# A change to a kernel

A Trainium2 kernel in Tile. Each change is traced through the code before it is run; then its result is given, and at the end why.

## The inputs

From the reference program:

~~~python
D_MODEL = 2048
BATCH = 1
SEQ = 512
DEPTH = 2
N_MIXERS = 2
N_FOX = (DEPTH + 1) // 2
N_RWKV = DEPTH // 2
FOX_HEAD_DIM = 64
FOX_HEADS = D_MODEL // FOX_HEAD_DIM
Q_BLOCK = 128
RWKV_HEAD_DIM = 64
RWKV_HEADS = D_MODEL // RWKV_HEAD_DIM
DECAY_LORA = max(32, int(round(1.8 * math.sqrt(D_MODEL) / 32)) * 32)
ICLR_LORA = max(32, int(round(1.8 * math.sqrt(D_MODEL) / 32)) * 32)
VRES_LORA = max(32, int(round(1.3 * math.sqrt(D_MODEL) / 32)) * 32)
N_SHIFT_MIX = 6
NORM_EPS = 1e-6
LNX_EPS = 64e-5
kernel_name = "fox_rwkv7_interleaved_adaln_trunk"
_drawn_inputs = setup_inputs
def setup_inputs(seed: int = 0) -> dict:
    key = jax.random.key(seed)
    ks = iter(jax.random.split(key, 40))
    D, H = D_MODEL, FOX_HEADS
    def nrm(shape, scale):
        return jax.random.normal(next(ks), shape, jnp.float32) * scale
    def uni(shape, lo, hi):
        return jax.random.uniform(next(ks), shape, jnp.float32, minval=lo, maxval=hi)
    return {
        "x": nrm((BATCH, SEQ, D), 1.0),
        "c": nrm((BATCH, D), 1.0),
        "norm_w": 1.0 + nrm((DEPTH, D), 0.02),
        "w_mod": nrm((DEPTH, D, 3 * D), D ** -0.5),
        "b_mod": nrm((DEPTH, 3 * D), 0.02),
        "fox_w_in": nrm((N_FOX, D, 4 * D + H), D ** -0.5),
        "fox_b_f": uni((N_FOX, H), 1.0, 4.0),
        "fox_q_norm_w": 1.0 + nrm((N_FOX, FOX_HEAD_DIM), 0.02),
        "fox_k_norm_w": 1.0 + nrm((N_FOX, FOX_HEAD_DIM), 0.02),
        "fox_w_out": nrm((N_FOX, D, D), D ** -0.5),
        "rwkv_mu": uni((N_RWKV, N_SHIFT_MIX, D), 0.0, 1.0),
        "rwkv_w_in": nrm((N_RWKV, 4, D, D), D ** -0.5),
        "rwkv_w0": uni((N_RWKV, D), -6.0, -1.0),
        "rwkv_w1": nrm((N_RWKV, D, DECAY_LORA), D ** -0.5),
        "rwkv_w2": nrm((N_RWKV, DECAY_LORA, D), 0.5 * DECAY_LORA ** -0.5),
        "rwkv_a0": nrm((N_RWKV, D), 0.1),
        "rwkv_a1": nrm((N_RWKV, D, ICLR_LORA), D ** -0.5),
        "rwkv_a2": nrm((N_RWKV, ICLR_LORA, D), 0.5 * ICLR_LORA ** -0.5),
        "rwkv_v0": nrm((N_RWKV, D), 0.1),
        "rwkv_v1": nrm((N_RWKV, D, VRES_LORA), D ** -0.5),
        "rwkv_v2": nrm((N_RWKV, VRES_LORA, D), 0.5 * VRES_LORA ** -0.5),
        "rwkv_k_k": 0.85 + nrm((N_RWKV, D), 0.02),
        "rwkv_k_a": 1.0 + nrm((N_RWKV, D), 0.02),
        "rwkv_r_k": nrm((N_RWKV, RWKV_HEADS, RWKV_HEAD_DIM), 0.1),
        "rwkv_lnx_w": 1.0 + nrm((N_RWKV, D), 0.02),
        "rwkv_lnx_b": nrm((N_RWKV, D), 0.02),
        "rwkv_w_out": nrm((N_RWKV, D, D), D ** -0.5),
    }
def setup_inputs(seed=0):
    import zlib
    import numpy as np
    out = dict(_drawn_inputs(seed))
    spreads = {}
    factors = {'norm_w': 3.114,
     'fox_q_norm_w': 8.0,
     'fox_k_norm_w': 8.0,
     'rwkv_a0': 3.169,
     'rwkv_v0': 2.924,
     'rwkv_lnx_w': 40.631,
     'rwkv_lnx_b': 39.123,
     'rwkv_k_k': 4.902,
     'rwkv_k_a': 2.676}
    for name, (base, spread) in spreads.items():
        noise = np.random.default_rng([zlib.crc32(name.encode()), seed]).standard_normal(out[name].shape)
        drawn = base * np.exp(spread * noise) if base else spread * noise
        out[name] = __import__('jax').numpy.asarray(drawn.astype(out[name].dtype))
    for name, factor in factors.items():
        out[name] = (out[name] * factor).astype(out[name].dtype)
    return out
~~~

## The kernel

This version passes the check below. Parts that the changes do not touch are left out, as marked.

~~~python
from contextlib import ExitStack, contextmanager
from heapq import heappop, heappush
import numpy as np
import concourse.bass as bass
import concourse.tile as tile
from concourse import mybir
from concourse.masks import make_identity
F = mybir.dt.float32
R = mybir.dt.float32r
AF = mybir.ActivationFunctionType
OP = mybir.AluOpType
AX = mybir.AxisListType
# ... lines 13 to 16 left out
D = 2048
KT = D // P
# ... lines 19 to 21 left out
C = 64
NCH = T // C
# ... lines 24 to 38 left out
def lay(x, c, norm_w, w_mod, b_mod, fox_w_in, fox_b_f, fox_q_norm_w, fox_k_norm_w,
# ... lines 40 to 49 left out
    st = [wi[:, 4 * D:]]
    for j in range(2):
        for i in range(3):
            st.append(wi[:, i * D + j * P:i * D + (j + 1) * P])
    o["wst0"] = ac(np.concatenate(st[:6], 1).reshape(KT, P, NS0))
# ... lines 55 to 89 left out
class Flow:
    def __init__(self):
        self.t, self.n, self.heap = 0, 0, []
    def start(self, at, task):
        self.n += 1
        heappush(self.heap, (at, self.n, task))
    def run(self):
        while self.heap and self.heap[0][0] <= self.t:
            at, _, task = heappop(self.heap)
            d = next(task, None)
            if d is not None:
                self.start(max(at, self.t - 0.8) + d, task)
    def drain(self):
        while self.heap:
            self.t = max(self.t, self.heap[0][0])
            self.run()
def body(ctx, tc, a, out, dbg=None, stop=0):
# ... lines 107 to 121 left out
    def psum(name, **tags):
# ... lines 123 to 126 left out
        assert sum(tags.values()) <= 8
# ... lines 128 to 166 left out
    for i, n in enumerate((2, 0, 5)):
# ... lines 168 to 222 left out
        for h in range(0, KT, WK):
            w = wload(src[:, h:h + WK, :], WK, P)
            for k in range(WK):
                mm3(o, w, k, A[h + k], h + k == 0, h + k == KT - 1)
        return o
    mdone = set()
    def mod_unit(mp, cb, l, part, t):
        for h in range(2):
            s = slice(h * D // 2, (h + 1) * D // 2)
            w = mp.tile([P, D // 2], F, tag="wm", name="wm", bufs=3)
            sp.dma_start(w, a["wmodT"][l, part * KT + t][:, s])
            yield 4.5
            dve.tensor_tensor_reduce(out=w, in0=w, in1=cb[:, s], scale=1.0, scalar=0.0,
                                     op0=OP.mult, op1=OP.add,
                                     accum_out=mraw[:, 3 * l + part - 2, 2 * t + h:2 * t + h + 1])
            mdone.add((l, part, t, h))
        m0, m1 = (mraw[:, 3 * l + part - 2, 2 * t + h:2 * t + h + 1] for h in range(2))
        b = vecs[:, V_BM + 3 * l + part, t:t + 1]
        if part == 1:
            b = bsc[:, l, t:t + 1]
        o = (shift, scale, gate)[part][:, l, t:t + 1]
        pool.tensor_scalar(o, m0, m1, b, op0=OP.add, op1=OP.add)
        if part == 1:
            pool.tensor_scalar(o, o, vecs[:, V_NW + l, t:t + 1], 1.0, op0=OP.mult, op1=OP.mult)
    def silu_c(mp):
        cb = mp.tile([P, D], F, name="cb", bufs=1)
        cs = mp.tile([P, KT], F, name="cs", bufs=1)
        i = act.activation(cs, vecs[:, V_C], AF.Silu)
        return cb, cs, i
    def table(name, after):
        with tc.issue_after(after.ins):
            i = act.preload_act_table_set(name)
        return tc.issue_after(i.ins)
    def rstd_of(q, src, e, ev, tag, refine=True, bufs=None):
        r = q.tile([P, T], F, tag=tag, name=tag, bufs=bufs)
        act.activation(r, src, AF.Ln, bias=e)
        act.activation(r, r, AF.Exp, scale=-0.5)
        if refine:
            u = q.tile([P, T], F, tag=tag + "u", name=tag + "u", bufs=1)
            dve.scalar_tensor_tensor(out=u, in0=src, scalar=ev, in1=r, op0=OP.add, op1=OP.mult)
            dve.scalar_tensor_tensor(out=u, in0=u, scalar=-0.5, in1=r, op0=OP.mult, op1=OP.mult)
            dve.scalar_tensor_tensor(out=r, in0=u, scalar=1.5, in1=r, op0=OP.add, op1=OP.mult)
        return r
    def load(q, src, tag, shape=(P, T), bufs=None):
        t = q.tile(list(shape), F, tag=tag, name=tag, bufs=bufs)
        sp.dma_start(t, src)
# ... lines 269 to 275 stand in the diff
                  for n, t in enumerate(tiles[i:i + 1 + (i in pairs)], i)]
            units += us[0][:PLEAD] if len(us) > 1 else us[0]
            for u, v in zip(us[0][PLEAD:], us[1] if len(us) > 1 else ()):
                units += [u, v]
            if len(us) > 1:
                units += us[1][KT - PLEAD:]
            i += len(us)
        starts = {}
        for i, k in units:
            starts.setdefault((i, k // WK), (i, k))
        parts = list(starts)
        ws, used = {}, set()
        def fetch(n):
            i, h = parts[n]
            raw = wp.tile([P, WK, P], F, tag="raw", name="raw", bufs=3)
            sp.dma_start(raw, tiles[i][0][:, h * WK:h * WK + WK, :])
            yield 4.5
            while n and parts[n - 1] not in ws or n > 3 and parts[n - 4] not in used:
                yield 0.2
            hi = wp.tile([P, WK, P], R, tag="whi", name="whi")
            lo = wp.tile([P, WK, P], R, tag="wlo", name="wlo")
            act_hi(hi, raw)
            yield 1
            dve.tensor_tensor(out=lo, in0=raw, in1=hi, op=OP.subtract)
            ws[parts[n]] = hi, lo
# ... lines 301 to 307 stand in the diff
            at.setdefault(starts[parts[n - 4]], []).append(fetch(n))
        last = {id(t[1]): i for i, t in enumerate(tiles)}
        banks, seen = {}, set()
        for i, k in units:
            src, acts, done, j = tiles[i][:4]
            first = i not in seen
            while first and i > 1 and i - 2 not in freed:
                fl.t += 0.2
                fl.run()
            if first:
                seen.add(i)
                banks[i] = bank("pj")
                at.setdefault((i, max(k, KT - lead)), []).append(ending(done(j, banks[i], i), i))
            for t in at.pop((i, k), ()):
                fl.start(fl.t, t)
            fl.run()
            while (id(acts), k) not in ready or (i, k // WK) not in ws:
                fl.t += 0.2
                fl.run()
            mm3(banks[i], ws[i, k // WK], k % WK, acts[k], first, k == KT - 1)
            if k % WK == WK - 1:
                used.add((i, k // WK))
            if last[id(acts)] == i:
                spent.add((id(acts), k))
            if k == KT - 1:
                ends.add(i)
    NZ = 9
    A = []
    act_pool("ap0", 16)
    psum("ps0", pj=2, ss=1, S=2, tr=2, pv=1)
    with ExitStack() as s0:
        lq = s0.enter_context(tc.tile_pool(name="lq", bufs=2, reuse_waits="tile"))
        cst, zst = ExitStack(), ExitStack()
        s0.callback(zst.close)
        s0.callback(cst.close)
        zq = zst.enter_context(tc.tile_pool(name="zs", bufs=1, side="right", reuse_waits="tile"))
        cbp = cst.enter_context(tc.tile_pool(name="cb", bufs=1, side="right", reuse_waits="tile"))
        zs = [zq.tile([P, T], F, name=f"zs{i}") for i in range(NZ)]
        with tc.tile_pool(name="st0", bufs=2, reuse_waits="tile") as q:
            for e in (pe, act, dve, sp):
                e.on = True
            xs, wms = [], []
            def xload(k):
                x = q.tile([P, T], F, tag=f"r{k}", name=f"x{k}", bufs=1)
                sp.dma_start(x, a["xT"][k])
                xs.append(x)
            def wm_load(n, parts=1):
                if n >= 2 * KT:
                    return
                w = q.tile([P, D], F, tag="wm", name="wm", bufs=3)
                m = D // parts
                for i in range(parts):
                    sp.dma_start(w[:, i * m:(i + 1) * m],
                                 a["wmodT"][0, (1 - n % 2) * KT + n // 2][:, i * m:(i + 1) * m])
                wms.append(w)
            def mod0(n, parts=1):
                if n >= 2 * KT:
                    return
                k, part, w, m = n // 2, 1 - n % 2, wms[n], D // parts
                acc = (bsc[:, 0, k:k + 1] if part else vecs[:, V_BM, k:k + 1])
                for i in range(parts):
                    s = slice(i * m, (i + 1) * m)
                    o = (scale if part else shift)[:, 0, k:k + 1] if i == parts - 1 else \
                        mraw[:, part, i:i + 1]
                    dve.tensor_tensor_reduce(out=w[:, s], in0=w[:, s], in1=cb[:, s], scale=1.0,
                                             scalar=acc, op0=OP.mult, op1=OP.add, accum_out=o)
                    acc = o
            rws, ws = {}, {}
            def w_load(k):
                if k < KT:
                    rws[k] = q.tile([P, 1, NS0], F, tag="raws", name="raw")
                    sp.dma_start(rws[k], a["wst0"][k:k + 1].rearrange("k p n -> p k n"))
            def w_hi(k):
                if k < KT:
                    hi = q.tile([P, 1, NS0], R, tag="whis", name="whi")
                    act_hi(hi, rws[k])
                    ws[k] = hi, q.tile([P, 1, NS0], R, tag="wlos", name="wlo")
            def operand(k):
                if k >= KT:
                    return
                xn = q.tile([P, T], F, tag="xn", name="xn")
                dve.scalar_tensor_tensor(out=xn, in0=xs[k], scalar=vecs[:, V_NW, k:k + 1],
                                         in1=rstd, op0=OP.mult, op1=OP.mult)
                act.activation(xn, xn, AF.Identity, scale=scale[:, 0, k:k + 1],
                               bias=shift[:, 0, k:k + 1])
                A.append(new_act(k))
                act_hi(A[k][0], xn)
                if k:
                    dve.tensor_tensor(out=ws[k][1], in0=rws[k], in1=ws[k][0], op=OP.subtract)
# ... lines 397 to 402 stand in the diff
                    j, g = zt[n]
                    zraw[n] = wp.tile([P, WK, P], F, tag="raw", name="raw", bufs=3)
                    sp.dma_start(zraw[n], a["wz"][j][:, g * WK:g * WK + WK, :])
            def z_split(n):
                if n < len(zt):
                    hi = wp.tile([P, WK, P], R, tag="whi", name="whi")
                    lo = wp.tile([P, WK, P], R, tag="wlo", name="wlo")
                    split(hi, lo, zraw.pop(n))
                    zw[n] = hi, lo
            def z_unit(n, i):
                j, g = zt[n]
                if i == 0:
                    zo[n] = bank("pj")
                mm3(zo[n], zw[n], i, A[g * WK + i], i == 0, i == WK - 1)
                if i == WK - 1:
                    zend.append(n)
            def zadds():
                while zend:
                    n = zend.pop(0)
                    j, g = zt[n]
                    if g == 0:
                        act.activation(zs[j], zo.pop(n), AF.Copy)
                    else:
                        dve.tensor_tensor(out=zs[j], in0=zs[j], in1=zo.pop(n), op=OP.add)
            cb, cs, i = silu_c(cbp)
            s0.enter_context(table("natural_log_exp_and_others", i))
            for k in range(8):
                xload(k)
            wm_load(0, 2)
            for k in range(8, KT):
                xload(k)
            wm_load(1, 2)
            w_load(0)
            wm_load(2)
            for n in range(2):
                z_load(n)
            for i in range(4):
                o = bank("tr")
                for n in range(4 * i, 4 * i + 4):
                    pe.matmul(o[:, n % 4 * P:(n % 4 + 1) * P],
                              cs[:, n:n + 1].broadcast_to([P, P]), ident, start=True, stop=True)
                act.activation(cb[:, i * T:(i + 1) * T], o, AF.Copy)
            ss = bank("ss")
            for k in range(KT):
                sq = q.tile([P, T], F, tag=("sq", "xn")[k % 2], name="sq")
# ... lines 448 to 464 left out
            dve.tensor_tensor(out=ws[0][1], in0=rws[0], in1=ws[0][0], op=OP.subtract)
            u = q.tile([P, T], F, tag="sq", name="rs0u")
            dve.scalar_tensor_tensor(out=u, in0=ss, scalar=1e-6, in1=rstd, op0=OP.add,
                                     op1=OP.mult)
            dve.scalar_tensor_tensor(out=u, in0=u, scalar=-0.5, in1=rstd, op0=OP.mult,
                                     op1=OP.mult)
            dve.scalar_tensor_tensor(out=rstd, in0=u, scalar=1.5, in1=rstd, op0=OP.add,
                                     op1=OP.mult)
            operand(0)
            w_load(1)
            wm_load(3)
            wm_load(4)
            act.activation(blkr, blk, AF.Copy)
            act.activation(centerr, center, AF.Copy)
            for n in range(2):
                z_split(n)
            z_load(2)
            z_load(3)
            mod0(2)
            mod0(3)
            st = [bank(t) for t in ("tr", "pv", "ss", "tr", "S", "S")]
            cols = [(0, P)] + [(32 + i * P, 32 + (i + 1) * P) for i in range(5)]
            nz = 2 * WK
            for k in range(KT):
                w_hi(k + 1)
                for part in range(3):
                    for o, (m0, m1) in list(zip(st, cols))[2 * part:2 * part + 2]:
                        mm3(o[0:m1 - m0, :], ws[k], 0, A[k], k == 0, k == KT - 1, m0, m1)
                    if k < WK:
                        if part:
                            z_unit(part - 1, k)
                    else:
                        for n in range(nz, nz + (2 + (part == 1) if k < 2 * WK else 3)):
                            z_unit(n // WK, n % WK)
                            if n % WK == 0:
                                z_split(n // WK + 2)
                                z_load(n // WK + 4)
                            nz += 1
                    if part == 0:
                        operand(k + 1)
                        w_load(k + 2)
                    else:
                        zadds()
                        mod0(2 * k + 3 + part)
                        wm_load(2 * k + 4 + part)
                if k == WK - 3:
                    z_split(2)
                    z_split(3)
# ... lines 513 to 525 stand in the diff
        cmask = q.tile([P, T], F, name="cmask", bufs=1)
        pool.memset(cmask, 0.0)
        pool.affine_select(out=cmask[:, T - P:], in_=cmask[:, T - P:], pattern=[[-1, P]],
                           compare_op=OP.is_ge, fill=-1e30, base=0, channel_multiplier=1)
        def until(i):
            while i is not None and i not in ends:
                yield 0.2
        def norm(j, i, o, e):
            yield from until(e)
            while lock or j and j - 1 not in cut:
                yield 0.2
            lock.add(j)
            sq = q.tile([P, T], F, tag="sq", name="sq", bufs=1)
            act.activation(sq, o, AF.Square)
            yield 0.6
            h = q.tile([P, T], R, tag="sqh", name="h", bufs=1)
            l = q.tile([P, T], R, tag="sql", name="l", bufs=1)
            act_hi(h, sq)
            yield 0.6
            dve.tensor_tensor(out=l, in0=sq, in1=h, op=OP.subtract)
            yield 1.6
            ss = bank("ss")
            pe.matmul(ss, blkr, h, start=True, stop=False)
            pe.matmul(ss, blkr, l, start=False, stop=True)
            yield 0.6
            r = q.tile([P, T], F, tag="rs", name="rs", bufs=1)
            act.activation(r, ss, AF.Ln, bias=eps)
            act.activation(r, r, AF.Exp, scale=-0.5)
            yield 1.4
            u = q.tile([P, T], F, tag="rsu", name="rsu", bufs=1)
            dve.scalar_tensor_tensor(out=u, in0=ss, scalar=1e-6, in1=r, op0=OP.add, op1=OP.mult)
            dve.scalar_tensor_tensor(out=u, in0=u, scalar=-0.5, in1=r, op0=OP.mult, op1=OP.mult)
            yield 1.2
            dve.scalar_tensor_tensor(out=r, in0=u, scalar=1.5, in1=r, op0=OP.add, op1=OP.mult)
            t = q.tile([P, T], F, tag="t", name="t")
            dve.scalar_tensor_tensor(out=t, in0=o, scalar=qkw[:, 1:2] if i else qwn, in1=r,
                                     op0=OP.mult, op1=OP.mult)
            lock.clear()
            freed.add(e)
            yield 2
            nt[j, i] = t
        HS = (slice(0, 64), slice(64, 128))
        OFF = [0, 1, 3, 6]
        def gates(fp):
            u, e, lf = (q.tile([P, T], F, tag="Sm", name=n, bufs=3)[0:32] for n in "uel")
            act.activation(u, fp[0:32], AF.Identity, bias=bf)
            yield 0.6
            act.activation(e, u, AF.Abs)
            act.activation(e, e, AF.Exp, scale=-1.0)
            act.activation(e, e, AF.Ln, bias=one[0:32])
            yield 1.6
            dve.scalar_tensor_tensor(out=lf, in0=u, scalar=0.0, in1=e, op0=OP.min,
                                     op1=OP.subtract)
            on, cum = (q.tile([P, T], F, tag=f"pT{i}0", name="on", bufs=1)[0:32]
                       for i in range(2))
            pool.memset(on, 1.0)
            dve.tensor_tensor_scan(out=cum, data0=on, data1=lf, initial=0.0, op0=OP.mult,
                                   op1=OP.add)
            yield 2
            for i, (sg, row, r0) in enumerate(((1.0, qrow, 2), (-1.0, krow, 0))):
                hr = q.tile([P, T], R, tag=f"k1{i}", name="cr", bufs=1)[0:32]
                pr = q.tile([P, 10 * P], F, tag="pr", name="cs")
                hi, lo = pr[0:32, 0:T], pr[0:32, T:2 * T]
                act.activation(hr, cum, AF.Copy, scale=sg)
                act.activation(hi, hr, AF.Copy)
                yield 1
                dve.scalar_tensor_tensor(out=lo, in0=cum, scalar=sg, in1=hi, op0=OP.mult,
                                         op1=OP.subtract)
                sp.dma_start(row[r0], hi)
# ... lines 595 to 600 stand in the diff
            m = slice(i * P, (i + 1) * P)
            S = bank("S")
            pe.matmul(S[:, :n], q1[:, m], k1[:, :n], start=True, stop=False)
            pe.matmul(S[:, :n], q2[:, m], k2[:, :n], start=False, stop=True)
            yield 0.8
            Sm = q.tile([P, T], F, tag="Sm", name="Sm", bufs=3)
            mx = q.tile([P, 3], F, tag="mx", name="mx", bufs=6)
            dve.tensor_tensor_reduce(out=Sm[:, :n], in0=S[:, :n], in1=cmask[:, T - n:],
                                     scale=1.0, scalar=-3e38, op0=OP.add, op1=OP.max,
                                     accum_out=mx[:, 0:1])
            pool.tensor_scalar(mx[:, 1:2], mx[:, 0:1], -1.0, 1.0, op0=OP.mult, op1=OP.mult)
            yield 1.6
            pi = pr[:, OFF[i] * P:OFF[i] * P + n]
            act.activation(pi, Sm[:, :n], AF.Exp, bias=mx[:, 1:2], accum_out=mx[:, 2:3])
            yield 1.2
            rc = q.tile([P, 1], F, tag="rc", name="rc", bufs=4)
# ... lines 617 to 623 stand in the diff
            pool.dma_start(qs[64:68], qrow[:, 2 * j:2 * j + 2, :])
            pool.dma_start(ks[64:68], krow[:, 2 * j:2 * j + 2, :])
            r = []
            for h in range(2):
                s, t = HS[h], HS[1 - h]
                q1, k1 = (q.tile([P, T], R, tag=f"{n}1{h}", name=n + "1", bufs=1)
                          for n in "qk")
                q2, k2 = qs[:, h], ks[:, h]
                act_hi(q1[s], fq[s])
                act_hi(k1[s], fk[s])
                yield 1.1
                dve.tensor_tensor(out=q1[t], in0=fq[s], in1=q1[s], op=OP.subtract)
                dve.tensor_tensor(out=k2[0:64], in0=fk[s], in1=k1[s], op=OP.subtract)
                act_hi(k1[t], fk[s])
                act_hi(q2[0:64], fq[s])
                yield 1.1
                r.append((q1, k1, q2, k2))
            cut.add(j)
            yield 1
            while j == 0 and ((1, 0) not in nt or (1, 1) not in nt):
                yield 0.2
            prs = []
            for h in range(2):
                prs.append(q.tile([P, 10 * P], F, tag="pr", name="pr"))
                for i in range(4):
                    fl.start(fl.t, score(r[h], prs[h], i))
                    yield SCORE
            sdone.add(j)
            yield 4.5
            while j not in vts or j and j - 1 not in odone:
                yield 0.2
            pT = []
            for h in range(2):
                ts = []
                for b in range(4):
                    tr = bank("tr")
                    m = T - b * P
                    for i in range(b, 4):
                        pe.transpose(tr[:, (i - b) * P:(i - b + 1) * P],
                                     prs[h][:, (OFF[i] + b) * P:(OFF[i] + b + 1) * P], ident)
                    yield 0.6
                    t = q.tile([P, m], F, tag=f"pT{h}{b}", name="pT", bufs=1)
                    if b % 2:
                        dve.tensor_copy(t, tr[:, :m])
                    else:
                        act.activation(t, tr[:, :m], AF.Copy)
                    ts.append(t)
                    yield 0.6
                pT.append(ts)
            yield 1
            pv = bank("pv")
            v = vts.pop(j)
            for b in range(4):
                for h in range(2):
                    pe.matmul(pv[64 * h:64 * h + 64, b * P:], v[:, b, 64 * h:64 * h + 64],
                              pT[h][b], start=b == 0, stop=b == 3, skip_group_check=True)
                yield 0.6
            t = lq.tile([P, T], F, tag="og", name="og")
            act.activation(t, pv, AF.Copy)
            yield 1.5
            sp.dma_start(ogd[j], t)
            odone.add(j)
        def values(j, o, e):
            yield from until(e)
            vT = q.tile([P, T], F, tag="vT", name="vT", bufs=1)
            act.activation(vT, o, AF.Copy)
            yield 2.5
            sp.dma_start(vfT[j], vT)
            tr = bank("tr")
            for i in range(4):
                pe.transpose(tr[:, i * P:(i + 1) * P], vT[:, i * P:(i + 1) * P], ident)
            yield 1
            v = q.tile([P, 4, P], F, tag="vt", name="vt")
            dve.tensor_copy(v, tr.rearrange("p (i c) -> p i c", i=4))
            yield 1
            vts[j] = v
        def first():
# ... lines 701 to 712 stand in the diff
            yield from until(e)
            z = q.tile([P, T], F, tag="zt", name="zt", bufs=2)
            act.activation(z, o, AF.Copy)
            yield 0.6
            pool.tensor_tensor(out=zs[j], in0=zs[j], in1=z, op=OP.add)
            yield 1.5
            sp.dma_start(zrd[j], zs[j])
        def mods(us):
            for u in us:
                fl.start(fl.t, mod_unit(q, cb, *u))
                yield MOD
        def zed(j, o, e):
            z = lq.tile([P, T], F, tag="z", name="z")
            if j < KT - 2:
                yield from until(e)
                act.activation(z, o, AF.Copy)
                yield 1.5
                sp.dma_start(zrd[j], z)
                zdone.add(j)
                return
            while j not in odone:
                yield 0.2
            og = load(lq, ogd[j], "og")
            yield from until(e)
            act.activation(z, o, AF.Silu)
            freed.add(e)
            yield 1
            dve.tensor_tensor(out=z, in0=z, in1=og, op=OP.mult)
            yield 1
            while len(G) < j:
                yield 0.2
            yield from halve(j, z)
        def gate0(j):
            while not free["g0"]:
                yield 0.2
            free["g0"] -= 1
            og = load(gz[0], ogd[j], "og0", bufs=4)
            z = gs[j] = load(gz[0], zrd[j], f"g{j}")
            yield 4
            act.activation(z, z, AF.Silu)
            yield 1
            dve.tensor_tensor(out=z, in0=z, in1=og, op=OP.mult)
            yield 1.2
            gdone.add(j)
            free["g0"] += 1
        def gatings():
            while len(odone) < KT or len(mdone) < 8 * KT:
                yield 0.2
            yield 0.5
            sq0.close()
            cst.close()
            zst.close()
            xp.append(s0.enter_context(tc.tile_pool(name="x1", bufs=1)))
            gz.append(gst.enter_context(tc.tile_pool(name="gz", bufs=1, reuse_waits="tile")))
            for j in range(KT - 2):
                while j not in zdone:
                    yield 0.2
                fl.start(fl.t, gate0(j))
                yield G0
        def halve(k, g):
            G.append(new_act(k))
            act_hi(G[k][0], g)
            yield 0.6
            dve.tensor_tensor(out=G[k][1], in0=g, in1=G[k][0], op=OP.subtract)
            ready.add((id(G), k))
        def gathering():
            for k in range(KT - 2):
                while k not in gdone or (id(A), k) not in spent:
                    yield 0.1
                fl.start(fl.t, halve(k, gs[k]))
                yield 0.3
        def output(j, o, e):
            xr = load(lq, a["xT"][j], "z")
            yield from until(e)
            x = xp[0].tile([P, T], F, name=f"x1{j}")
            dve.scalar_tensor_tensor(out=x, in0=o, scalar=gate[:, 0, j:j + 1], in1=xr,
                                     op0=OP.mult, op1=OP.add)
            sp.dma_start(x1d[j], x)
            x1.append(x)
            if j == 0:
                act.preload_act_table_set("natural_log_exp_and_others")
                acc.append(xp[0].tile([P, T], F, name="acc"))
                act.activation(acc[0], x, AF.Square)
            else:
                sq = lq.tile([P, T], F, tag="og", name="sq")
                act.activation(sq, x, AF.Square)
                if j == KT - 1:
# ... lines 800 to 806 stand in the diff
        zdone = set(range(NZ))
        for e in (pe, dve, act):
            e.on = True
        pe.clock = fl
# ... lines 811 to 817 stand in the diff
        tiles.append((a["wv"][1], A, values, 1))
        for j in range(2, KT):
            for i, w in enumerate(("wq", "wk")):
                tiles.append((a[w][j], A, lambda j, o, e, i=i: norm(j, i, o, e), j))
            tiles.append((a["wv"][j], A, values, j))
        tiles += [(a["wz"][j], A, zed, j) for j in range(NZ, KT)]
        at = {}
        n = len(tiles)
# ... lines 826 to 832 stand in the diff
        for i, t in enumerate(acc):
            pe.matmul(ss, onesD, t, start=i == 0, stop=i == 1)
        r1 = xp[0]
        rstd1 = rstd_of(r1, ss, eps, 1e-6, "rs1")
        if stop == 1:
            return
        act_pool("ap1", 17)
        psum("ps1", pj=2, S=2, x=2, y=2)
        A = []
        ks = [bank(t) for t in ("pj", "pj", "x", "x", "S", "S")]
        with tc.tile_pool(name="st1", bufs=2, reuse_waits="tile") as q:
            rws, ws, xns, hps, gms, mks = ({} for _ in range(6))
            def w_load(k):
                if k < KT:
                    rws[k] = q.tile([P, 1, NS1], F, tag="raws", name="raw", bufs=3)
                    sp.dma_start(rws[k], a["wst1"][k:k + 1].rearrange("k p n -> p k n"))
            def w_hi(k):
                if k < KT:
                    hi = q.tile([P, 1, NS1], R, tag="whis", name="whi", bufs=3)
                    act_hi(hi, rws[k])
                    ws[k] = hi, q.tile([P, 1, NS1], R, tag="wlos", name="wlo", bufs=3)
            def hidden(k):
                if k >= KT:
                    return
                xn = q.tile([P, T], F, tag="xn", name="xn")
                dve.scalar_tensor_tensor(out=xn, in0=x1[k], scalar=scale[:, 1, k:k + 1],
                                         in1=rstd1, op0=OP.mult, op1=OP.mult)
                xns[k] = xn
            def shifted(k):
                if k >= KT:
                    return
                xn = xns.pop(k)
                hp = hps[k] = q.tile([P, T + 1], F, tag="hp", name="hp", bufs=5)
                pool.memset(hp[:, 0:1], 0.0)
                act.activation(hp[:, 1:], xn, AF.Identity, bias=shift[:, 1, k:k + 1])
                sp.dma_start(h1d[k], hp)
                g = gms[k] = q.tile([P, T], F, tag="g", name="g", bufs=4)
                act.activation(g, hp[:, 1:], AF.Copy, scale=omu[:, 0, k:k + 1])
            def mix(k):
                if k >= KT:
                    return
                m = mks[k] = q.tile([P, T], F, tag="m", name="m")
                dve.scalar_tensor_tensor(out=m, in0=hps[k][:, 0:T],
                                         scalar=vecs[:, V_MU + 2, k:k + 1], in1=gms.pop(k),
                                         op0=OP.mult, op1=OP.add)
                A.append(new_act(k))
# ... lines 879 to 888 left out
            def w_lo(k):
                if k < KT:
                    dve.tensor_tensor(out=ws[k][1], in0=rws.pop(k), in1=ws[k][0],
# ... lines 892 to 911 left out
            for k in range(KT):
# ... lines 913 to 920 left out
                w = ws.pop(k)
                for i, o in enumerate(ks):
# ... lines 923 to 931 left out
    fl = Flow()
    NK = KT - len(ks)
# ... lines 934 to 943 left out
    tab = set()
    ends, ups, vd, qd, rd, yd, zd = (set() for _ in range(7))
    def until(i):
        while i not in ends:
# ... lines 948 to 951 left out
    def need(tag):
        r = rings[tag]
        while len(r) > 1 and r[len(r) - 2] > fl.t:
# ... lines 955 to 957 left out
    def need2(tag):
        r = rings[tag]
        while any(r[i] > fl.t for i in range(max(0, len(r) - 2), len(r))):
# ... lines 961 to 978 left out
    def take(tag):
        while not free[tag]:
            yield 0.2
        free[tag] -= 1
    def mixed(i, to, old, k, m):
        while len(to) < k or k and (id(old), k - 1) not in spent:
# ... lines 985 to 990 left out
        ready.add((id(to), k))
        free["m"] += 1
    def mixing(i, to, old):
        for k in range(KT):
            while (i, k) not in premixed:
# ... lines 996 to 1080 left out
    def lora_up(q, j, n):
        while (j // 4, n) not in uw:
# ... lines 1083 to 1108 left out
    def values(j, o, e):
        while (j, 2) not in ups:
            yield 0.2
        yield from take("vf")
        yield from take("sv")
        sv = load(vq, svd[j], "sv", bufs=1)
        vv = load(vq, vfT[j], "vf", bufs=2)
        yield 5
        yield from until(e)
        dve.tensor_tensor(out=vv, in0=vv, in1=o, op=OP.subtract)
        yield 0.7
        dve.tensor_tensor(out=vv, in0=vv, in1=sv, op=OP.mult)
        free["sv"] += 1
        yield 0.7
        dve.tensor_tensor(out=vv, in0=vv, in1=o, op=OP.add)
        freed.add(e)
        yield 3
        sp.dma_start(of(vvd, j), u3(vv))
        n = yield from need("S")
        tr = bank("S")
        for i in range(4):
            pe.transpose(tr[:, i * P:(i + 1) * P], vv[:, i * P:(i + 1) * P], ident)
        yield 1
        vt = vq.tile([P, 4, P], F, tag="vt", name="vt", bufs=1)
        act.activation(vt, tr.rearrange("p (i c) -> p i c", i=4), AF.Copy)
        read("S", n)
        yield 2.5
        for h in range(2):
            sp.dma_start(vtd[j // NJ].rearrange("(i p) h j d -> h j p i d", i=4)[h, j % NJ],
                         vt[:, :, DH * h:DH * h + DH])
        free["vf"] += 1
        vd.add(j)
# ... lines 1141 to 1153 left out
    md = set()
    gabs, eIs, qts = {}, [], []
    def keys(q, j):
# ... lines 1157 to 1181 left out
        at = q.tile([P, NCH, C], F, tag="at", name="at", bufs=2)
        yield 0.7
        dve.scalar_tensor_tensor(out=at, in0=kk, scalar=-1.0, in1=eI[:, :, 0:C],
# ... lines 1185 to 1200 left out
        sp.dma_start(of(atd, j), u3(at.rearrange("p c t -> p (c t)")))
# ... lines 1202 to 1208 left out
        for c in range(4):
            for h in range(2):
                pe.matmul(gs[h][:, c * P:(c + 1) * P],
                          bk[HS[h], 0, 2 * c:2 * c + 2].rearrange("p c t -> p (c t)"),
                          at[HS[h], 2 * c:2 * c + 2].rearrange("p c t -> p (c t)"),
# ... lines 1214 to 1237 left out
    def invert(q, grp):
        yield 3
        while not md >= set(range(4 * grp, 4 * grp + 4)):
# ... lines 1241 to 1258 left out
    def inverse(q, js):
# ... lines 1260 to 1281 left out
        for i in range(2):
            for c in range(NCH):
                for p, (top, low) in enumerate(RS):
# ... lines 1285 to 1300 left out
        for i in range(2):
            for c in range(NCH):
                for p, (top, low) in enumerate(RS):
# ... lines 1304 to 1321 left out
    def stage(q, g, u):
# ... lines 1323 to 1349 left out
        while any(NJ * g + i not in vd for i in range(NJ)):
# ... lines 1351 to 1424 left out
    def hop():
        n = fl.t // HOP
        while fl.t // HOP == n:
            yield 0.1
    def recur(q):
        for m in range(NG * NCH):
            g, u, c = m // NCH, m // UC % NU, m % UC
            last = m % NCH == NCH - 1
            while m not in staged or not last and m + 1 not in svs:
                yield 0.1
            if "v" in dbg:
                print("chain", m, fl.t, len(ends))
# ... lines 1437 to 1483 left out
    def normed(q, g, u, y):
        ys = q.tile([P, T], F, tag="ys", name="ys")
        act.activation(ys, y, AF.Copy)
        while (g, u) not in staged:
# ... lines 1488 to 1528 left out
    def gated(j, o, e):
# ... lines 1530 to 1535 left out
        while j not in yd:
# ... lines 1537 to 1547 left out
        else:
            while len(G) < j:
                yield 0.2
            yield from halve(j, z)
    def halve(k, g):
# ... lines 1553 to 1556 left out
        ready.add((id(G), k))
    def gated_act(k, g):
        while len(G) < k or k and (id(Az), k - 1) not in spent:
# ... lines 1560 to 1562 left out
    def gathering():
        for k in range(KT - 2):
            while k not in zd:
# ... lines 1566 to 1584 left out
    def side(q):
        for j, o in enumerate(ks):
# ... lines 1587 to 1590 left out
        while len(lb) < 4:
# ... lines 1592 to 1609 left out
        while len(ups) < 3 * KT:
# ... lines 1611 to 1620 left out
        for j in range(KT):
            if "v" in dbg:
                print("keys", j, fl.t, len(ends))
# ... lines 1624 to 1626 left out
        while len(qd) < KT or len(premixed) < 3 * KT:
# ... lines 1628 to 1637 left out
        def stages():
            for n in range(NG * NU):
                g, u = divmod(n, NU)
                while any(NJ * g + i not in rd for i in range(NJ)):
# ... lines 1642 to 1647 left out
    ready = {(id(A), k) for k in range(KT)}
    at = {}
    tiles = [(a["wk1"][j], A, kept, j) for j in range(KT - NK, KT)]
    tiles += [(a["wr"][j], Ar, recept, j) for j in range(KT)]
    tiles += [(a["wv1"][j], Av, values, j) for j in range(KT)]
    tiles += [(a["wz1"][j], Az, gated, j) for j in range(KT)]
    tiles += [(a["wo1"][j], G, output, j) for j in range(KT)]
# ... lines 1655 to 1659 left out
    for n, task in ((n0, mixing(1, Ar, A)), (n1, mixing(0, Av, Ar)), (n2, mixing(2, Az, Av)),
                    (n3, gathering())):
        at[n - 2, 0] = [task]
    backbone(fl, tiles, at, ready, ends, {n - i for n in (n0, n1, n2, n3) for i in (0, 2)}, 14)
# ... lines 1664 to 1681 left out
~~~

## The check

Each version is built for the chip and then run in the instruction-level simulator with its race detector on. The run must end, and the outputs must be finite and agree with the reference within bounds. A version can fail by a data race, a semaphore race, a deadlock, NaN or inf, wrong values, a read of memory that it has not written, or a refusal by the build. The simulator fills memory that was never written with NaN and refuses most reads of bytes that still belong to an earlier tile. Tile gives a tile its slot at its first write; tiles of one tag take their slots in the order in which the code first writes them, while other ready work may be reordered; a deadlock over slots is found when the kernel is built.

## Change 1, to the kernel above

~~~diff
--- before.py
+++ after.py
@@ -269,7 +269,7 @@
         return t
     freed, spent = set(), set()
     PLEAD = 4
-    def backbone(fl, tiles, at, ready, ends, pairs=(), lead=6):
+    def backbone(fl, tiles, at, ready, ends, pairs=(), lead=6, pre=()):
         units, i = [], 0
         while i < len(tiles):
             us = [[(n, k) for k in range(t[4] if len(t) > 4 else 0, KT)]
@@ -301,7 +301,9 @@
         def ending(task, i):
             yield from task
             freed.add(i)
-        for n in range(4):
+        for n, w in enumerate(pre):
+            ws[parts[n]] = w
+        for n in range(len(pre), 4):
             for _ in fetch(n):
                 pass
         for n in range(4, len(parts)):
@@ -397,6 +399,7 @@
                     zadds()
                 dve.tensor_tensor(out=A[k][1], in0=xn, in1=A[k][0], op=OP.subtract)
             zt = [(j, 0) for j in range(NZ)] + [(j, g) for g in (1, 2) for j in range(NZ)]
+            zt += [(j, 3) for j in range(4)]
             zraw, zw, zo, zend = {}, {}, {}, []
             def z_load(n):
                 if n < len(zt):
@@ -513,13 +516,16 @@
                     z_load(4)
                     z_load(5)
                 ws.pop(k)
+            z_split(3 * NZ + 2)
             zadds()
+            z_split(3 * NZ + 3)
+            pre = [zw[3 * NZ + j] for j in range(4)]
             for e in (pe, act, dve, sp):
                 e.on = False
         fl = Flow()
         freed.clear()
         ends, cut, lock, sdone, odone, gdone, ready = (set() for _ in range(7))
-        nt, vts = {}, {}
+        nt, vts, gset = {}, {}, set()
         sq0, gst = ExitStack(), ExitStack()
         s0.callback(sq0.close)
         q = sq0.enter_context(tc.tile_pool(name="at", bufs=2, reuse_waits="tile"))
@@ -595,6 +601,7 @@
                 sp.dma_start(row[r0 + 1], lo)
                 for r in (2 - r0, 3 - r0):
                     sp.dma_start(row[r], on)
+            gset.add(0)
         def score(qk, pr, i):
             q1, k1, q2, k2 = qk
             n = P * (i + 1)
@@ -617,7 +624,7 @@
             dve.reciprocal(rc, mx[:, 2:3])
             pool.tensor_scalar(pi, pi, rc, 1.0, op0=OP.mult, op1=OP.mult)
         def pair(j):
-            while (j, 0) not in nt or (j, 1) not in nt or j and j - 1 not in sdone:
+            while (j, 0) not in nt or (j, 1) not in nt or j and j - 1 not in sdone or not gset:
                 yield 0.2
             fq, fk = nt[j, 0], nt[j, 1]
             qs, ks = (q.tile([68, 2, T], R, tag=n + "2", name=n + "2", bufs=1) for n in "qk")
@@ -701,12 +708,12 @@
             t = lq.tile([P, T], F, tag="z", name="k0")
             act.activation(t, st[2], AF.Copy)
             fl.start(fl.t, norm(0, 0, st[1], None))
-            fl.start(fl.t + 0.4, gates(st[0]))
             yield 4
             fl.start(fl.t, norm(0, 1, t, None))
-            fl.start(fl.t, values(0, st[3], None))
+            fl.start(fl.t + 4, gates(st[0]))
             yield 4
             fl.start(fl.t, norm(1, 0, st[4], None))
+            fl.start(fl.t + 6, values(0, st[3], None))
             yield 3
             fl.start(fl.t, norm(1, 1, st[5], None))
         def zfin(j, o, e):
@@ -800,7 +807,7 @@
                     acc.append(sq)
                     return
                 pool.tensor_tensor(out=acc[0], in0=acc[0], in1=sq, op=OP.add)
-        SCORE, MOD, G0 = 2.0, 8.5, 2
+        SCORE, MOD, G0 = 2.0, 8.0, 2
         G, x1, acc, xp, gz = [], [], [], [], []
         free = {"g0": 4}
         gs = {}
@@ -811,7 +818,7 @@
         fl.start(3, first())
         for j in range(KT):
             fl.start(0, pair(j))
-        fl.start(12, mods([(0, 2, t) for t in range(KT)] + [(1, 1, t) for t in range(KT)] +
+        fl.start(70, mods([(0, 2, t) for t in range(KT)] + [(1, 1, t) for t in range(KT)] +
                          [(1, 0, t) for t in range(KT)] + [(1, 2, t) for t in range(KT)]))
         fl.start(0, gatings())
         tiles = [(a["wz"][j], A, zfin, j, KT - WK) for j in range(NZ)]
@@ -826,7 +833,7 @@
         at[n - 2, 0] = [gathering()]
         ready |= {(id(A), k) for k in range(KT)}
         tiles += [(a["wo0"][j], G, output, j) for j in range(KT)]
-        backbone(fl, tiles, at, ready, ends, {n - 2, n} if 1 else ())
+        backbone(fl, tiles, at, ready, ends, {n - 2, n}, pre=pre)
         fl.drain()
         gst.close()
         ss = bank("ss")
~~~

### Trace

1. Hunks in order.
 - `backbone` gains `pre=()`.
 - `ws[parts[n]]` is seeded from `pre`; the synchronous `fetch` loop becomes `range(len(pre), 4)`.
 - `zt` gains four entries `(j, 3)`.
 - After the k loop: `z_split(3 * NZ + 2)`, `zadds()`, `z_split(3 * NZ + 3)`, then `pre = [zw[3 * NZ + j] ...]`. Tags raw, whi and wlo of `wp` are touched.
 - `gset` is created; `gates` adds to it at its end; `pair` waits on it.
 - `first`: `gates` starts later, and so does `values(0)`. PSUM tags tr (`st[0]`, `st[3]`) are held longer.
 - `MOD` goes from 8.5 to 8.0; `mods` starts at 70 instead of 12.
 - The `backbone` call passes `pre`.

2. Index range of the longer `zt`. NZ = 9, and three groups were already done before `zfin` starts at `KT - WK`, so WK = 4 with KT = 16. The old length is 27 and the new one 31; 27 + j is `(j, 3)`. Units issued: k 0..3 give 8, so `nz = 8`. k 4..7 give 2 + 3 + 2 = 7 each, 28 in all. k 8..15 give 9 each, 72 in all. The total is 108 = 27 * 4, so `z_unit` stops at n = 26 and never touches the new entries.

3. Are all four new entries loaded and split before `pre` reads `zw`? At the start of unit m the code does `z_split(m + 2)` and `z_load(m + 4)`.
 - First trip, m = 2: split 4, load 6. Loads 4 and 5 stand at `k == WK - 3`.
 - Middle trip, m = 14: split 16, load 18.
 - Last trips, both in k = 15: m = 25 (n = 100) does split 27, load 29; m = 26 (n = 104) does split 28, load 30.
 The two added calls are splits 29 and 30, and `zraw.pop` finds both. `zw[27..30]` therefore all exist, with hi and lo written.

4. Do the bytes match what the backbone wants? Tiles 0..8 are `(a["wz"][j], A, zfin, j, KT - WK)`, with units k = 12..15. Pairs are `{n - 2, n}`, far from these, so `parts[0..3]` are (0,3), (1,3), (2,3), (3,3). The load takes `[:, g * WK:g * WK + WK, :]` with g = 3, which is 12:16. The removed `fetch` read the same slice, `h * WK` with h = 3. Both make `[P, WK, P]` F raw and R hi/lo pairs in the same order, and `mm3` takes `ws[i, k // WK]` with `k % WK`. The match is exact.

5. Slots. Raw has three buffers: after split 28 and load 30, only 29 and 30 are outstanding. When load 30 is issued, split 27 has already been issued. For whi/wlo the buffer count stands in a line left out, but the removed synchronous fetches also kept four pairs live before the first use. Splits 29 and 30 follow every matmul of units 25 and 26 in the code, and those matmuls depend on nothing later. Could split 30 wait on something behind it? It waits for unit 26's weights to be released by PE, and that unit needs only A, its own split and a pj bank freed by a `zadds` that stands before split 30. No cycle forms. The tiles belong to `wp`, not to `q` of "st0", so closing that pool does not end them.

6. `fetch` for n = 4 onward: `parts[n - 1] not in ws` with n = 4 looks up `parts[3]`, which is seeded. `parts[0] not in used` clears once unit (0, 15) is issued. The second backbone call passes no `pre`, so `range(0, 4)` is the old behaviour. Clean.

7. Does the later `gates` let `pair(0)` read `qrow` before it is written? `pair` issues `pool.dma_start(qs[64:68], qrow...)`. Dependencies follow code order, so the write must be traced first. `gset.add(0)` stands after the row loop, at the body level of `gates`, after all `sp.dma_start(row[r], on)`. The term `or not gset` holds `pair` until then, and `j > 0` also waits on `sdone`. The suspicion closes on that line. It also puts the tags Sm, pT00, pT10, k10, k11 and pr in the order gates, then pair.

8. Can the new wait loop for ever? `gates` reads `st[0]`, yields fixed times, and waits for no set. With `first` at 3: `norm(0, 0)` at 3, `norm(0, 1)` at 7, `gates` at 11, `norm(1, 0)` at 11, `norm(1, 1)` at 14, `values(0)` at 17. `gates` ends near 17. `norm(0, 1)` waits on `lock` until about 9 and sets `nt` near 17, so `pair(0)` starts at almost the old time. `norm(1, *)` waits for `cut`, which `pair(0)` sets. It progresses.

9. PSUM tr: `st[0]` and `st[3]` hold both slots. The next `bank("tr")` comes from `values(0)` near 19.5, after `gates` issued its read of `st[0]` near 11 and after `vT` read `st[3]`. `values(1)` must wait for tile 9 to end, after 36 + 16 = 52 units; even if it came first, it would take the slot `gates` leaves. `pair(0)` transposes only once `0 in vts`. Bank ss is freed by the k0 copy at the top of `first`, unchanged. No circular hold appears.

10. `mods` at 70 with 64 units 8.0 apart ends near 70 + 63 * 8 + 9 = 583. Each unit holds at most two of three "wm" slots: loads at 8u and 8u + 4.5, uses at 8u + 4.5 and 8u + 9. `gatings` waits for `len(mdone) < 8 * KT`, that is 4 * 16 * 2 = 128 entries. Each `mdone.add` stands after its `dve.tensor_tensor_reduce`, so `sq0.close()` and `cst.close()` come after the last use of `wm` and `cb`.

11. Is a mod result read too early? `output` reads `gate[:, 0, j]` after `until(e)`. Its tile needs G, which needs `gdone`, hence `gatings`, hence all 128. Layer-1 scale and shift are used after `fl.drain()`. While `gatings` is late, the backbone only advances `fl.t` by 0.2 and runs tasks, so `mods` still finishes. `zed(14)` and `zed(15)` free their banks before waiting on G.

12. Legality: no new kind of operand appears. The splits reuse SBUF tiles and engines, and Pool touches no PSUM, consistent with the Trainium skill's PSUM page, which bars GpSimd from it.

13. Weighing. The riskiest new access is the first backbone matmul reading `ws[parts[0..3]]` from `pre`. It is closed by splits 27 and 28 in the loop, splits 29 and 30 after it, and the matching group 3 slice. The delayed `qrow`/`krow` writes are closed by `gset`. What remains is the unseen `wp` buffer count and the engine wrapper. The forecast is that the version passes.

Verdict before the run: it passes the check (chance of passing: 88 in 100).

### Result

The version passed the check. It also gave the right result on a Trainium2 chip.

## Why change 1 passed

A near version produced NaN or inf:

~~~text
NonfiniteError: krow_114 has 4096 nan elements, 100%
~~~

From that version to this one:

~~~diff
--- before.py
+++ after.py
@@ -526,5 +526,5 @@
         freed.clear()
         ends, cut, lock, sdone, odone, gdone, ready = (set() for _ in range(7))
-        nt, vts = {}, {}
+        nt, vts, gset = {}, {}, set()
         sq0, gst = ExitStack(), ExitStack()
         s0.callback(sq0.close)
@@ -602,4 +602,5 @@
                 for r in (2 - r0, 3 - r0):
                     sp.dma_start(row[r], on)
+            gset.add(0)
         def score(qk, pr, i):
             q1, k1, q2, k2 = qk
@@ -624,5 +625,5 @@
             pool.tensor_scalar(pi, pi, rc, 1.0, op0=OP.mult, op1=OP.mult)
         def pair(j):
-            while (j, 0) not in nt or (j, 1) not in nt or j and j - 1 not in sdone:
+            while (j, 0) not in nt or (j, 1) not in nt or j and j - 1 not in sdone or not gset:
                 yield 0.2
             fq, fk = nt[j, 0], nt[j, 1]
~~~

The easiest break was `pair(0)` reading `krow` before `gates` had written it. Tasks are traced at their `Flow` times, and a read traced before its write has nothing to wait for.

`first` starts at 3 and starts `gates(st[0])` at 3 + 4 + 4 = 11. Its yields before the qrow stores sum to 0.6 + 1.6 + 2 + 1 = 5.2, and 1 more comes before the krow stores. So they fall near 16.2 and 17.2.

`norm(0, 1)` starts at 7, gets the lock near 9, clears it 6.0 later and sets `nt` near 17. Without `or not gset`, `pair(0)` can therefore issue `pool.dma_start(ks[64:68], krow[:, 2 * j:2 * j + 2, :])` after the qrow stores but before the krow stores.

The near version lacks only the `gset` lines, and its message fits: krow, 4 x 2 x 512 = 4096 elements, 100% NaN. Before the change, `gates` started near 3.4 and ended near 9.6, which protected the read.

The rule comes from the code order and the stated NaN fill. `gset.add(0)` stands after every `sp.dma_start(row[r], on)`, so the read is now traced later. The seeded weights also hold: splits 27 to 30 match parts (0,3) to (3,3).

The trace in hindsight. The forecast was right, and step 7 decided it: it asked of `qrow` the question that the near version fails on `krow`, and closed it for both with `gset.add(0)` after the stores.

Recounted: 8 + 28 + 72 = 108 units, splits 27 to 30, `gates` ending near 17.2, `nt` near 17, 64 mods ending near 583, and 128 `mdone` entries.

Step 13 put the seeded weights first in risk and `gset` second; the only run of a neighbour shows the krow read breaking, with about 0.2 between the two times.

Step 5 rested on a left-out buffer count for `wp`, and on the unprinted `split`; the pass settles that doubt for the simulator, and the correct chip run agrees.

To carry over. When a change delays the task that writes a DRAM buffer in such a task-scheduled trace, sum the yields of writer and reader, and check that a flag set after the last store gates the reader.
